# A change to a kernel

A Trainium2 kernel in raw Bass. Each change is traced through the code before it is run; then its result is given, and at the end why.

## The inputs

From the reference program:

~~~python
D_MODEL = 1024
BATCH = 1
SEQ = 256
DEPTH = 1
PLE_DIM = 256
EPS = 1e-6
SSD_HEADS = 16
SSD_HEAD_DIM = 64
SSD_INNER = SSD_HEADS * SSD_HEAD_DIM
SSD_GROUPS = 2
SSD_STATE = 64
SSD_CONV = 4
SSD_CHUNK = 128
SSD_CONV_CH = SSD_INNER + 2 * SSD_GROUPS * SSD_STATE
ATT_HEADS = 16
ATT_HEAD_DIM = 64
ATT_INNER = ATT_HEADS * ATT_HEAD_DIM
MOBA_BLOCK = 256
MOBA_TOPK = 3
MOBA_QCHUNK = 16
ROPE_THETA = 10000.0
IN_SPLITS = (SSD_INNER, SSD_CONV_CH, SSD_HEADS, ATT_INNER, ATT_INNER, ATT_INNER, D_MODEL, D_MODEL)
IN_WIDTH = 7440
N_GROUPS = 4
EXPERTS_PER_GROUP = 8
TOPK_IN_GROUP = 2
D_EXPERT = 256
CHUNK = 64
HEAD_SIZE = 64
D_RWKV = D_MODEL
N_RWKV_HEADS = D_RWKV // HEAD_SIZE
D_CONV = D_MODEL
CONV_WIDTH = 31
D_DECAY_LORA = 64
D_AAA_LORA = 64
D_GATE_LORA = 128
D_FF = 4 * D_MODEL
N_BRANCHES = 2
RMS_EPS = 1e-6
LN_EPS = 1e-5
GN_EPS = 64e-5
DECAY_OFFSET = 0.5
COL_RKV = 3 * D_RWKV
COL_GLU = 2 * D_CONV
COL_GATE = N_BRANCHES * D_MODEL
_drawn_inputs = setup_inputs
def setup_inputs(seed=0):
    out = dict(first_inputs(seed))
    for name, value in second_inputs(seed + 1).items():
        if name != "x":
            out[name + "_2"] = value
    return out
def setup_inputs(seed=0):
    import zlib
    import numpy as np
    out = dict(_drawn_inputs(seed))
    spreads = {}
    factors = {'b_router_group': 8.0,
     'b_router_expert': 3.037,
     'ple_norm_w': 5.988,
     'b_gate_2': 3.402,
     'aaa_a0_2': 4.016,
     'k_k_2': 47.617,
     'k_a_2': 3.591,
     'ln_x_g_2': 4.08,
     'ln_x_b_2': 8.0,
     'conv_b_2': 4.31,
     'conv_ln_g_2': 3.192,
     'conv_ln_b_2': 8.0,
     'norm_ff_g_2': 3.181}
    for name, (base, spread) in spreads.items():
        noise = np.random.default_rng([zlib.crc32(name.encode()), seed]).standard_normal(out[name].shape)
        drawn = base * np.exp(spread * noise) if base else spread * noise
        out[name] = __import__('jax').numpy.asarray(drawn.astype(out[name].dtype))
    for name, factor in factors.items():
        out[name] = (out[name] * factor).astype(out[name].dtype)
    return out
~~~

## The kernel

This version passes the check below. Parts that the changes do not touch are left out, as marked.

~~~python
import math
from contextlib import ExitStack
import numpy as np
import concourse.bass as bass
from concourse import mybir
F32 = mybir.dt.float32
F32R = mybir.dt.float32r
I32 = mybir.dt.int32
ALU = mybir.AluOpType
ACT = mybir.ActivationFunctionType
AX = mybir.AxisListType
ds = bass.ds
P = 128
SEQ = 256
NT = SEQ // P
D = 1024
KC = D // P
EPS = 1e-6
IN_W = 7440
IN_TW = 496
IN_T = IN_W // IN_TW
IN2_W = 7168
TW = 512
QF = 2 * TW
RING = 4
MOE_RING = 12
PROJ_RING = 6
C_Z, C_XBC, C_DT, C_Q, C_K, C_V, C_GS, C_GA = 0, 1024, 2304, 2320, 3344, 4368, 5392, 6416
NH, DH = 16, 64
# ... lines 30 to 32 left out
Q_IN = 0
# ... lines 34 to 36 left out
Q_MOE = Q_OUT + 8
N_EXP = 32
DE = 256
Q_PLE = Q_MOE + 6 * N_EXP
# ... lines 41 to 48 left out
CONST = {}
def constants():
    i = np.arange(P)
    parts = []
    def put(name, a):
        at = sum(x.shape[1] for x in parts)
        CONST[name] = (at, at + a.shape[1])
        parts.append(np.ascontiguousarray(a, dtype=np.float32))
# ... lines 57 to 79 left out
    return np.concatenate(parts, axis=1)
constants()
N_CONST = max(b for _, b in CONST.values())
class Order:
    def __init__(self, eng, sem):
        self.eng, self.sem, self.base, self.n = eng, sem, 0, 0
    def mark(self, ins):
        ins.then_inc(self.sem, 1)
        self.n += 1
    def settle(self):
        self.eng.wait_ge(self.sem, self.base + self.n)
    def step(self, ins):
        self.mark(ins)
        self.settle()
    def body(self, start, i, per):
        self.base, self.n = start + i * per, 0
    def after(self, start, times, per):
        assert self.n == per, (self.n, per)
        self.base, self.n = start + times * per, 0
    def count(self):
        return self.base + self.n
class Again:
    def __init__(self, sem, before):
        self.sem, self.before = sem, before
    def at(self, n):
        return self.sem, self.before + n
# ... lines 106 to 118 left out
    LOW_DONE.append(sum(split_by_vector(m) == split_by_vector(_n) for m in range(_n + 1)))
def at_turn(counts, n, i, per):
    if not per:
# ... lines 122 to 129 stand in the diff
        def sb(name, shape, dt=F32):
            return ctx.enter_context(nc.sbuf_tensor(name, shape, dt))
        def sem(name):
# ... lines 133 to 136 left out
        const = sb("const", [P, N_CONST])
        cols = sb("cols", [P, len(NORMS), KC])
        mul = sb("mul", [P, 3, KC])
        xres = sb("xres", [P, NT, D])
        t0h = sb("t0h", [P, KC, SEQ], F32R)
# ... lines 142 to 149 stand in the diff
        def con(name):
            a, b = CONST[name]
            return const[:, a:b]
        ident = con("ident")
        def carve(at, *shape):
            n = int(np.prod(shape))
            assert at + n <= WORK, (at, n)
            v = work[:, at:at + n]
            if len(shape) == 1:
# ... lines 159 to 164 stand in the diff
            if len(shape) == 1:
                return v
            names = "abcd"[:len(shape)]
            return v.rearrange(f"p ({' '.join(names)}) -> p {' '.join(names)}", **dict(zip(names, shape)))
# ... lines 169 to 173 left out
        consts_loaded = sem("consts_loaded")
        x_loaded, early_ready = sem("x_loaded"), sem("early_ready")
        vec_loaded = sem("vec_loaded")
        dve_order = sem("dve_order")
        pool_order = sem("pool_order")
        more_raw = proj[:, :, :].rearrange("p t n -> p (t n)")[:, 12232:12232 + (PROJ_RING - RING) * QF]
# ... lines 180 to 183 left out
                return work_raw[:, (s - PROJ_RING) * QF:(s - PROJ_RING + 1) * QF]
            return raw[:, s, :] if s < RING else more_raw[:, (s - RING) * QF:(s - RING + 1) * QF]
        def raw_event(n):
# ... lines 187 to 193 stand in the diff
                eng.wait_ge(lo_by_dve, LOW_DONE[n] + per * i)
            else:
                eng.wait_ge(lo_by_dve if split_by_vector(n) else lo_by_pool, at_turn(LOW_DONE, n, i, per))
        def load(sp, n, pairs, i=0, per=0):
            before = n - (MOE_RING if Q_MOE + RING <= n < Q_PLE else RING)
            if before >= 0:
                wait_low(sp, before, i, per)
            for dst, src in pairs:
                sp.dma_start(dst, src).then_inc(raw_event(n)[0], 16)
        def split_high(act, n, i=0, per=0, width=QF):
            s = n % RING
            full, loaded = raw_event(n)
            act.wait_ge(full, at_turn(RAW_DONE, n, i, per) + loaded)
            wait_from(act, quarter_done, n - RING + 1 + per * i)
            nc.scalar.activation(whi[:, s, 0:width], raw_of(n)[:, 0:width], ACT.Copy).then_inc(hi_ready, 1)
        def split_low(eng, n, i=0, per=0, width=QF):
            s = n % RING
            eng.wait_ge(hi_ready, n + 1 + per * i)
            ins = (nc.vector if split_by_vector(n) else nc.gpsimd).tensor_tensor(
                wlo[:, s, 0:width], raw_of(n)[:, 0:width], whi[:, s, 0:width].bitcast(F32), ALU.subtract)
            ins.then_inc(lo_by_dve if split_by_vector(n) else lo_by_pool, 1)
# ... lines 215 to 218 left out
        def pair_view(buf, n, width):
            return buf[:, n % RING, 0:2 * width].rearrange("p (k n) -> p k n", k=2)
        def wide_quarter(pe, n, q, dst, hi, lo, width=TW, i=0, per=0, begun=False):
            wait_low(pe, n, i, per)
            wh, wl = pair_view(whi, n, width), pair_view(wlo, n, width)
# ... lines 224 to 238 left out
        def load_square(sp, n, w, quarters=range(8), order="(k p) n -> p k n"):
# ... lines 240 to 243 left out
        def square_product(pe, n, hi, lo, waits, turn=None):
            for s, v in waits:
                pe.wait_ge(s, v)
            for c in range(2):
                for q in range(4):
                    if turn is not None and c == 0:
                        pe.wait_ge(*turn.done(2 * q + 2))
                    wide_quarter(pe, n + 4 * c + q, q, bank[2 * c:2 * c + 2], hi, lo)
        class Turn:
            turned = sem("turned")
            high = sem("turned_high")
            low = sem("turned_low")
            index = splits = 0
            def __init__(self, src, gain, hi, lo):
                self.src = src
                self.gain, self.hi, self.lo = gain, hi, lo
                self.banks, self.chunks = Turn.index * (KC // 2), Turn.splits * KC
                Turn.index += 1
                Turn.splits += hi is not None
            def written(self, banks=KC // 2):
                return self.turned, self.banks + banks
            def done(self, chunks=KC):
                return self.low, self.chunks + chunks
            def part(self, k):
                return bank[4 + k // 2][:, (k % 2) * SEQ:(k % 2) * SEQ + SEQ]
            def pe(self, pe, waits, banks=range(KC // 2)):
                for s, v in waits:
                    pe.wait_ge(s, v)
                for b in banks:
                    for kk in range(2):
                        for t in range(NT):
                            at = kk * SEQ + t * P
                            tr = nc.tensor.transpose(bank[4 + b][:, at:at + P], self.src[:, t, (2 * b + kk) * P:(2 * b + kk + 1) * P],
                                                     ident)
                    tr.then_inc(self.turned, 1)
            def act(self, act, used, chunks=range(KC)):
                wait_from(act, quarter_done, used)
                for k in chunks:
                    if k % 2 == 0:
                        act.wait_ge(*self.written(k // 2 + 1))
                    scale = 1.0 if self.gain is None else self.gain[:, k:k + 1]
                    nc.scalar.activation(self.hi[:, k, :], self.part(k), ACT.Copy if self.gain is None else ACT.Identity,
                                         scale=scale).then_inc(self.high, 1)
            def dve(self, dve, chunks=range(KC)):
                for k in chunks:
                    dve.wait_ge(self.high, self.chunks + 2 * (k // 2) + 2)
                    hi = self.hi[:, k, :].bitcast(F32)
                    if self.gain is None:
                        ins = nc.vector.tensor_tensor(self.lo[:, k, :], self.part(k), hi, ALU.subtract)
                    else:
                        ins = nc.vector.scalar_tensor_tensor(out=self.lo[:, k, :], in0=self.part(k),
                                                             scalar=self.gain[:, k:k + 1], in1=hi,
                                                             op0=ALU.mult, op1=ALU.subtract)
                    ins.then_inc(self.low, 1)
        def in_rows(v):
            return v.rearrange("p (f k) -> p f k", k=KC)
        def by_chunk(v):
# ... lines 301 to 315 stand in the diff
            def act_squares(self, act, part, ready):
                f = slice(part * D // self.parts, (part + 1) * D // self.parts)
                for t in range(NT):
                    act.wait_ge(*ready(t))
                    at = NT * part + t
                    nc.scalar.activation(self.xn[:, t, f], self.src[:, t, f], ACT.Square,
                                         accum_out=self.stat[:, at:at + 1]).then_inc(self.squared, 1)
            def act_root(self, act):
                act.wait_ge(self.mean, self.before + 1)
                nc.scalar.activation(self.stat[:, 0:NT], self.stat[:, 0:NT], ACT.Sqrt).then_inc(self.root, 1)
            def act(self, act, ready):
                self.act_table(act)
                for part in range(self.parts):
# ... lines 329 to 334 stand in the diff
                                                       ALU.add))
                nc.vector.tensor_scalar(self.stat[:, 0:NT], self.stat[:, 0:NT], 1.0 / D, EPS,
# ... lines 337 to 358 stand in the diff
        convT = carve(2048 + 2590, XCH, SEQ)
        xdt = carve(7198, NT, D)
        xdtd = carve(9246, D)
# ... lines 362 to 366 left out
        xs = proj[:, :, C_XBC:C_XBC + D]
        cwT = tiny(8, 50)
        dtb, alog, dsk = tiny(58, 16), tiny(74, 16), tiny(90, 16)
        s_raw, s_neg, s_exp, s_u = (tiny(106 + 32 * j, NT, 16) for j in range(4))
        dt, dA = tiny(234, NT, 16), tiny(266, NT, 16)
        ecum = tiny(298, NT, 16)
        edec = tiny(330, 16)
        acum = dif[:, 0, 0, 0:64].rearrange("p (t a h) -> p t a h", t=NT, a=2)
        rows = carve(13470, P)
        cum = carve(13598, NT, 2, 16)
        xbc_turned, xbc_copied = sem("xbc_turned"), sem("xbc_copied")
        taps_turned, taps_ready = sem("taps_turned"), sem("taps_ready")
        conv_done, conv_active = sem("conv_done"), sem("conv_active")
        x_back, x_split, cb_done = sem("x_back"), sem("x_split"), sem("cb_done")
# ... lines 381 to 390 left out
        turn_y = Turn(y, gain("ssd_norm_w"), t0h, t0l)
# ... lines 392 to 399 left out
        posf = tiny(0, NT)
        amax, asum = tiny(2, 4, 2), tiny(10, 2, 2, 2)
        posi = sb("posi", [P, NT], I32)
        pos_loaded = sem("pos_loaded")
        sin_arg, sin_done = sem("sin_arg"), sem("sin_done")
# ... lines 405 to 407 left out
        turn_att = Turn(yatt, None, t0h, t0l)
        merged = proj[:, :, C_GS:C_GS + D]
        att_merged = sem("att_merged")
        turn_m = Turn(merged, None, t0h, t0l)
        mixed = sem("mixed")
        PAIRS = NH // 2
# ... lines 414 to 442 stand in the diff
                act.dma_start(dst, row(A[name][0], NH)).then_inc(vec_loaded, 16)
# ... lines 444 to 450 stand in the diff
                    split_low(pool, q, j, 4, 2 * IN_TW)
            with pool.Fori(0, (Q_ATT + 4 - Q_SSD) // 4) as j:
                for q in range(4):
# ... lines 454 to 465 left out
            pool.wait_ge(*heads_gated.at(5))
            with pool.Fori(0, (Q_END - ahead) // 4) as j:
                for q in range(4):
# ... lines 469 to 479 stand in the diff
                tile(p)
                for part in between.get(p, ()):
                    part(pe)
                if 9 <= p < 13:
                    pe_sums(pe, p - 9)
                if 10 <= p < 14:
                    pe_diagonal(pe, p - 10)
# ... lines 487 to 500 stand in the diff
                    split_high(act, Q_IN + 4 * p + q, width=2 * IN_TW)
                evac(p - 1)
                for part in between.get(p - 1, ()):
                    part(act)
# ... lines 505 to 510 left out
        def pe_xbc(pe):
            pe.wait_ge(evac_in, NT * XBC_TILES)
            pe.wait_ge(vec_loaded, N_VEC)
            pe.wait_ge(*turn_a.done())
            for b in range(XCH // 2):
                if b == 4:
                    pe.wait_ge(xbc_copied, 1)
                for kk in range(2):
                    for t in range(NT):
                        c = C_XBC + (2 * b + kk) * P
                        tr = nc.tensor.transpose(bank[4 + b % 4][:, kk * SEQ + t * P:kk * SEQ + (t + 1) * P],
# ... lines 522 to 530 stand in the diff
                mm = nc.tensor.matmul(bank[6][:, 32 * t + 16:32 * t + 32], con("ones"), dA[:, t, :],
                                      start=True, stop=True)
# ... lines 533 to 539 stand in the diff
                    for c in range(4):
                        tr = nc.tensor.transpose(bank[4 + 2 * t + h][:, c * P:(c + 1) * P],
                                                 convT[:, 4 * h + c, t * P:(t + 1) * P], ident)
                    tr.then_inc(x_back, 1)
        def pe_cb(pe):
            pe.wait_ge(x_split, 2 * NT)
            nc.tensor.transpose(bank[4][:, 0:P], convT[:, 8, 0:P], ident)
# ... lines 547 to 551 left out
            mm.then_inc(cb_done, 1)
# ... lines 553 to 582 left out
        def dve_ssd(dve, order):
            dve.wait_ge(vec_loaded, N_VEC)
            dve.wait_ge(evac_in, NT * XBC_TILES)
            order.mark(nc.vector.memset(xbcT[:, :, 0:PAD], 0.0))
            order.step(nc.vector.tensor_tensor(s_raw, proj[:, :, C_DT:C_DT + NH],
                                               dtb.unsqueeze(1).to_broadcast([P, NT, NH]), ALU.add))
            nc.vector.scalar_tensor_tensor(out=s_neg, in0=s_raw, scalar=-1.0, in1=s_raw, op0=ALU.mult,
                                           op1=ALU.min).then_inc(dt_arg, 1)
            for b in range(XCH // 2):
# ... lines 592 to 601 stand in the diff
                    if w == 0:
                        order.mark(nc.vector.tensor_scalar(convT[:, c, :], xbcT[:, c, 0:SEQ], tap, None, ALU.mult))
                    else:
                        ins = nc.vector.scalar_tensor_tensor(out=convT[:, c, :], in0=xbcT[:, c, w:w + SEQ], scalar=tap,
                                                             in1=convT[:, c, :], op0=ALU.mult, op1=ALU.add)
                        if w < 3:
                            order.mark(ins)
                        else:
                            ins.then_inc(conv_done, 1)
# ... lines 611 to 629 left out
            for t in range(NT):
                for h in range(2):
                    dve.wait_ge(x_back, 2 * t + h + 1)
                    src = bank[4 + 2 * t + h]
# ... lines 634 to 638 left out
            dve.wait_ge(cb_done, 1)
# ... lines 640 to 663 left out
            def differences(q):
                for t in range(NT):
                    dve.wait_ge(abc_done, 2 * q + t + 1)
                    wait_from(dve, mt_ready, 2 * (q - 1) + t + 1)
                    for h in range(4):
                        e = 4 * q + h
                        ins = nc.vector.tensor_scalar(dif[:, t, h, :], bank[6 + t][:, h * P:(h + 1) * P],
# ... lines 671 to 673 left out
                    ins.then_inc(dif_ready, 1)
# ... lines 675 to 691 left out
            for t in range(NT):
                nc.vector.tensor_tensor(y[:, t, :], y[:, t, :], proj[:, t, C_Z:C_Z + D], ALU.mult).then_inc(y_gated, 1)
            dve.wait_ge(y_squared, 4)
            nc.vector.tensor_scalar(stat[:, 0:4], stat[:, 0:4], 1.0 / 512, EPS, ALU.mult, ALU.add).then_inc(y_mean, 1)
            dve.wait_ge(y_root, 1)
            order.step(nc.vector.reciprocal(stat[:, 0:4], stat[:, 0:4]))
            for t in range(NT):
                for g in range(2):
                    o = y[:, t, 512 * g:512 * g + 512]
                    nc.vector.tensor_scalar(o, o, stat[:, 2 * t + g:2 * t + g + 1], None, ALU.mult).then_inc(y_normed, 1)
# ... lines 702 to 709 left out
        def act_dt_exp(act):
            act.wait_ge(vec_loaded, N_VEC)
# ... lines 712 to 722 left out
        def act_z(act):
            act.wait_ge(evac_in, NT * Z_TILES)
            for t in range(NT):
                z = proj[:, t, C_Z:C_Z + D]
# ... lines 727 to 736 left out
        def act_squares(act):
            act.wait_ge(y_gated, NT)
            act.wait_ge(diag_done, 8)
            for t in range(NT):
                for g in range(2):
                    nc.scalar.activation(xdt[:, t, 512 * g:512 * g + 512], y[:, t, 512 * g:512 * g + 512], ACT.Square,
                                         accum_out=stat[:, 2 * t + g:2 * t + g + 1]).then_inc(y_squared, 1)
            act.wait_ge(y_mean, 1)
            nc.scalar.activation(stat[:, 0:4], stat[:, 0:4], ACT.Sqrt).then_inc(y_root, 1)
        def act_after_in(act):
            turn_y.act(act, Q_SSD)
            act.wait_ge(evac_in, NT * IN_T)
            for c in (C_GS, C_GA):
                for t in range(NT):
                    g = proj[:, t, c:c + D]
                    nc.scalar.activation(g, g, ACT.Sigmoid).then_inc(gate_active, 1)
            for q in range(4, 8):
                split_high(act, Q_SSD + q)
            for q in range(4):
# ... lines 756 to 761 stand in the diff
            order.settle()
            order.step(nc.vector.tensor_scalar(tr1, ang, 1.0 / TWO_PI, None, ALU.mult))
            order.step(nc.vector.tensor_scalar(tr1, tr1, 12582912.0, None, ALU.add))
# ... lines 765 to 776 left out
        def act_angles(act):
            act.wait_ge(sin_arg, 1)
            nc.scalar.activation(sinb, sinb, ACT.Sin).then_inc(sin_done, 1)
            nc.scalar.activation(cosb, cosb, ACT.Sin).then_inc(sin_done, 1)
        ATT_DVE, ATT_POOL = 14, 22
        def rotate(eng, ops, order, i):
            if isinstance(i, int) and i == 0:
                eng.wait_ge(sin_done, 2)
                eng.wait_ge(evac_in, NT * IN_T)
# ... lines 786 to 789 left out
            for x in range(2):
                for a, c in ((0, C_Q), (1, C_K)):
                    src = proj[:, :, ds(c + P * (2 * i + x), P)].rearrange("p t (h a d) -> p t h a d", h=2, a=2)
                    x1, x2 = src[:, :, :, 0, :], src[:, :, :, 1, :]
# ... lines 794 to 849 left out
        def act_attention(act):
            def copy_qk(i):
                for x in range(2):
                    act.wait_ge(qk_turned, 2 * i + x + 1)
                    nc.scalar.copy(qkT[x].rearrange("p a s -> p (a s)"), bank[6 + x][:, :]).then_inc(qk_copied, 1)
            def step(i, more=True):
                for z in range(4):
# ... lines 857 to 861 left out
                    nc.scalar.activation(sc[z][:, P:384], sc[z][:, P:384], ACT.Exp, bias=amax[:, z, 1:2],
                                         scale=DH ** -0.5, accum_out=asum[:, x, 1, h:h + 1]).then_inc(exped, 1)
                for z in range(4):
                    act.wait_ge(p_turned, 4 * i + z + 1)
                    nc.scalar.copy(pT[z], bank[2 + z][:, 0:384]).then_inc(p_copied, 1)
# ... lines 867 to 987 left out
        def gu_loads(sp, n, e, q, u=0, per=0):
# ... lines 989 to 994 left out
        def down_load(sp, n, e, c, u=0, per=0):
# ... lines 996 to 1020 left out
        def router_loads(act):
# ... lines 1022 to 1030 left out
            act.dma_start(fnw, row(A["final_norm_w"], D)).then_inc(emb_loaded.sem, 16)
        def act_router(act):
            act.wait_ge(router_loaded, 64)
            nc.scalar.activation(rwh[:, :, :], rw, ACT.Copy).then_inc(rw_high, 1)
# ... lines 1035 to 1039 left out
            nc.scalar.copy(logit_t, bank[2][0:36, 0:SEQ]).then_inc(logits_copied, 1)
# ... lines 1041 to 1043 left out
            nc.scalar.copy(emb_t.rearrange("p k s -> p (k s)"), bank[4][:, :]).then_inc(emb_copied, 1)
            def copy_ple(h):
                for t in range(NT):
                    act.wait_ge(*ple_done.at(2 * (1 - h) + t + 1))
                    nc.scalar.copy(ple[:, t, 512 * h:512 * h + 512], bank[4 + 2 * h + t][:, :]).then_inc(ple_copied, 1)
# ... lines 1049 to 1054 left out
        def pe_router(pe):
# ... lines 1056 to 1064 left out
            for k in range(KC):
                pe.wait_ge(*turn_e.done(k + 1))
# ... lines 1067 to 1102 left out
        def dve_router(dve, order):
# ... lines 1104 to 1143 left out
            for j in range(JOBS):
                for t in range(NT):
                    ins = nc.vector.tensor_scalar(pick[:, j, t, :], con("slot"), key[:, t, j:j + 1], None, ALU.is_equal)
                    if (j, t) != (JOBS - 1, NT - 1):
                        order.mark(ins)
            ins.then_inc(picked, 1)
# ... lines 1150 to 1191 left out
        def act_gather(act, J, par):
            act.wait_ge(xg_raw, 2 * J + 2)
            nc.scalar.activation(t0h[:, :, par * P:(par + 1) * P], xgf, ACT.Copy).then_inc(xg_high, 1)
        def dve_gather_low(dve, J, par):
            dve.wait_ge(xg_high, J + 1)
            s = slice(par * P, (par + 1) * P)
            nc.vector.tensor_tensor(t0l[:, :, s], xgf, t0h[:, :, s].bitcast(F32), ALU.subtract).then_inc(xg_low, 1)
# ... lines 1199 to 1279 left out
        def act_experts(act):
# ... lines 1281 to 1283 left out
            def high(E, e_par):
                act.wait_ge(hid_turned, E + 1)
                nc.scalar.activation(t1h[:, 2 * e_par:2 * e_par + 2, 0:P],
                                     bank[2][:, 0:2 * P].rearrange("p (c s) -> p c s", c=2),
                                     ACT.Copy).then_inc(hid_high, 1)
# ... lines 1289 to 1466 left out
        def dve_ple(dve, order):
            norm_p.dve(dve, order)
            turn_p.dve(dve)
            for h in range(2):
                for t in range(NT):
# ... lines 1472 to 1474 left out
                    nc.vector.tensor_tensor(xres[:, t, f], xres[:, t, f], sgate[:, t, f], ALU.add).then_inc(gate_used, 1)
# ... lines 1476 to 1487 left out
        shifted = [carve(1024 * b, NT, TW) for b in range(2)]
# ... lines 1489 to 1496 left out
        rowbuf = [carve(11248 + 512 * b, TW) for b in range(2)]
        gT, g2 = lay(14592, SEQ), carve(12272, D)
        st2 = tiny(0, 16)
        norm_g = RmsNorm(xres, xn, stat)
        turn_g = Turn(xn, gain("norm_mix_g_2"), t0h, t0l)
        row_loaded, shift_loaded = ([sem(f"{n}{b}") for b in range(2)] for n in ("row_loaded", "shift_loaded"))
        row_used = sem("row_used")
        evac2 = Again(evac_in, NT * IN_T)
        lora_loaded = Again(router_loaded, 64)
# ... lines 1506 to 1513 stand in the diff
        c_copied = Again(ple_copied, 4)
        c_mean = Again(y_mean, 1)
        c_squared = Again(y_squared, 2 * NT)
# ... lines 1517 to 1535 left out
        def sp_in2(sp):
            v = A["w_in_2"][0].rearrange("(p k) n -> p k n", k=KC)
            for p, c in enumerate(TILES2):
                for q in range(4):
                    n = Q_IN2 + 4 * p + q
                    load(sp, n, [(pair_view(raw, n, TW), v[:, 2 * q:2 * q + 2, c * TW:(c + 1) * TW])])
# ... lines 1542 to 1559 left out
        def lora_loads(act):
            act.wait_ge(*norm_f.ready())
            def ld(dst, src):
                act.dma_start(dst, src).then_inc(lora_loaded.sem, 16)
# ... lines 1564 to 1581 left out
        def pe_in2(pe):
            turn_g.pe(pe, [norm_g.ready(), (gate_used, 4)])
            pe.wait_ge(*turn_g.done())
# ... lines 1585 to 1605 left out
            def first_chunks():
# ... lines 1607 to 1609 left out
                tr.then_inc(taps2_turned.sem, 1)
# ... lines 1611 to 1657 left out
        def act_in2(act):
# ... lines 1659 to 1667 left out
            def evac(p):
# ... lines 1669 to 1679 left out
                else:
                    f = slice((p - RKV2) * TW, (p - RKV2 + 1) * TW)
                    for t in range(NT):
                        nc.scalar.copy(rkv[:, t, f], bank[b + t][:, :]).then_inc(evac2.sem, 1)
# ... lines 1684 to 1689 left out
            for p in range(1, 13):
# ... lines 1691 to 1706 left out
                if 8 <= p < 12:
                    for w in range(8 * (p - 8), min(8 * (p - 7), W2)):
                        nc.scalar.activation(tap_diag[:, w, :], ident, ACT.Copy,
                                             scale=taps2[:, w * K2 + K2 - 1:w * K2 + K2]).then_inc(diag_made, 1)
                if p == 9:
                    act.wait_ge(*state_decay_done.at(1))
                    nc.scalar.activation(sdec, bank[4][:, 0:KC], ACT.Exp, scale=-S_DECAY).then_inc(state_decay_ready.sem, 1)
                if p == 12:
# ... lines 1715 to 1717 left out
                    nc.scalar.activation(FIRST[0], cs, ACT.Exp, scale=-S_DECAY).then_inc(pexp.sem, 1)
                    nc.scalar.activation(FIRST[2], cs, ACT.Exp, scale=S_DECAY).then_inc(pexp.sem, 1)
# ... lines 1720 to 1723 left out
                    nc.scalar.activation(FIRST[1], FIRST[1], ACT.Exp, scale=-S_DECAY).then_inc(pexp.sem, 1)
# ... lines 1725 to 1749 left out
        def dve_in2(dve, order):
            norm_g.dve(dve, order)
            turn_g.dve(dve)
            dve.wait_ge(*norm_g.ready())
# ... lines 1754 to 1757 left out
            dve.wait_ge(*turn_g.done())
            nc.vector.tensor_tensor(hT, t0h[:, :, :].bitcast(F32), t0l[:, :, :].bitcast(F32), ALU.add).then_inc(xw_ready, 1)
# ... lines 1760 to 1779 left out
            dve.wait_ge(*taps2_turned.at(1))
            nc.vector.tensor_copy(taps2, bank[6][:, 0:2 * P]).then_inc(taps2_ready.sem, 1)
            copy_u(0)
            dve.wait_ge(*taps2_ready.at(1))
            def convolve(at, steps):
                for z in range(at, min(at + steps, W2 * len(CONV_SETS))):
# ... lines 1786 to 1788 left out
                    for c in CONV_SETS[z // W2]:
# ... lines 1790 to 1793 left out
                        else:
                            ins = nc.vector.scalar_tensor_tensor(out=cvT[:, c, :] if w == W2 - 1 else partial(c),
# ... lines 1796 to 1799 left out
                            else:
                                ins.then_inc(conv2_done.sem, 1)
# ... lines 1802 to 1819 left out
        def pe_conv_back(pe):
# ... lines 1821 to 1823 left out
            pe.wait_ge(*taps2_ready.at(1))
# ... lines 1825 to 1851 left out
        def act_conv(act):
            def high(b):
                act.wait_ge(*c_active.at(2 * b + 2))
                r = slice(2 * b, 2 * b + 2)
                nc.scalar.activation(conv_parts(b)[0][:, r, :], cvT[:, r, :], ACT.Copy).then_inc(c_high.sem, 1)
            for b in range(KC // 2):
                act.wait_ge(*turn_c.written(b + 1))
                for k in (2 * b, 2 * b + 1):
                    nc.scalar.activation(cvT[:, k, :], turn_c.part(k), ACT.Silu, scale=gain("conv_ln_g_2")[:, k:k + 1],
                                         bias=gain("conv_ln_b_2")[:, k:k + 1]).then_inc(c_active.sem, 1)
# ... lines 1862 to 1916 left out
        HALF = [slice(64 * a, 64 * a + 64) for a in range(2)]
# ... lines 1918 to 1959 left out
        def pe_heads(pe):
# ... lines 1961 to 2164 left out
            def output_gate(h):
                if h:
                    pe.wait_ge(*turn_h.done(4))
# ... lines 2168 to 2172 left out
            def last():
# ... lines 2174 to 2184 left out
                pe.wait_ge(*turn_h.done(2))
# ... lines 2186 to 2196 left out
                pe.wait_ge(*turn_h.done(4))
# ... lines 2198 to 2203 left out
                for j in range(4, 8):
                    if j % 2 == 0:
                        pe.wait_ge(*turn_h.done(j + 2))
# ... lines 2207 to 2212 left out
        def act_heads(act):
            def decays(p):
                act.wait_ge(cs_done, p + 1)
                cs = bank[4][:, 0:2 * P].rearrange("p (t s) -> p t s", t=NT)
                nc.scalar.activation(Rt, cs, ACT.Exp, scale=-S_DECAY).then_inc(pexp.sem, 1)
                nc.scalar.activation(Pi, cs, ACT.Exp, scale=S_DECAY).then_inc(pexp.sem, 1)
            def decays_before(p):
                act.wait_ge(pdiff, p + 1)
                nc.scalar.activation(At, At, ACT.Exp, scale=-S_DECAY).then_inc(pexp.sem, 1)
            def copy_ar(p, c):
                act.wait_ge(*hturned.at(2 * p + 1))
                nc.scalar.copy(AR[c].rearrange("p t a s -> p (t a s)"), bank[5][:, :]).then_inc(ft_copied.sem, 1)
            def copy_bk(p):
                act.wait_ge(*hturned.at(2 * p + 2))
                nc.scalar.copy(BK.rearrange("p a t s -> p (a t s)"), bank[4][:, :]).then_inc(ft_copied.sem, 1)
            def grown(p, b, lev):
                for g in range(2):
                    r = slice(2 * g, 2 * g + 2)
                    act.wait_ge(x_made, 2 * (LEV - 1) * p + 2 * lev + g - 1)
                    if lev < LEV - 1:
                        new = bank[2 + g][:, 0:2 * P].rearrange("p (a u s) -> p a u s", a=2, u=2)
                        nc.scalar.copy(halves(Xm[:, r, :], lev)[0], halves(new[:, 0], lev)[0]).then_inc(xm_copied.sem, 1)
                        nc.scalar.copy(halves(XD[b][:, r, :], lev)[1], halves(new[:, 1], lev)[1]).then_inc(xt_copied, 1)
# ... lines 2236 to 2238 left out
            def diagonal(p, b):
                act.wait_ge(xt_copied, XT_COPIES * p + 2 * (LEV - 2))
                for r in HALF:
                    nc.scalar.copy(XT[b][r, :, r], XD[b][r, :, :]).then_inc(xt_copied, 1)
# ... lines 2243 to 2245 left out
            def copy_u(p, t):
                act.wait_ge(*u_made.at(2 * p + t + 1))
                nc.scalar.copy(Uo[:, t, :], bank[6][:, P:2 * P]).then_inc(uo_copied, 1)
# ... lines 2249 to 2283 left out
            def first():
# ... lines 2285 to 2288 left out
                for t in range(NT):
                    nc.scalar.activation(gates[:, t, 3 * TW:4 * TW], bank[2 + t][:, :], ACT.Sigmoid).then_inc(evac2.sem, 1)
# ... lines 2291 to 2327 left out
        def dve_heads(dve, order):
# ... lines 2329 to 2384 left out
            def mask(p, lev):
                for g in range(2):
                    dve.wait_ge(y_made, 2 * LEV * p + 2 * lev + g + 1)
                    y = bank[g][:, 0:P].rearrange("p (u s) -> p u s", u=2)
                    if lev == LEV - 1:
                        ins = nc.vector.tensor_copy(Ym[HALF[1], 2 * g:2 * g + 2, :], y[HALF[1]])
                    else:
                        ins = nc.vector.tensor_tensor((Xm if lev == 0 else Ym)[:, 2 * g:2 * g + 2, :], y,
                                                      con(f"level{lev}").unsqueeze(1).to_broadcast([P, 2, 64]), ALU.mult)
                    ins.then_inc(y_masked.sem, 1)
# ... lines 2395 to 2546 left out
        def pe_out2(pe):
# ... lines 2548 to 2550 left out
            pe.wait_ge(*turn_f.done())
# ... lines 2552 to 2611 left out
        def act_out2(act):
# ... lines 2613 to 2635 left out
            def high(j):
                for b in range(2):
                    act.wait_ge(*ff_turned.at(2 * j + b + 1))
                    nc.scalar.activation(t1h[:, 2 * b:2 * b + 2, :], bank[2 + b][:, :].rearrange("p (c s) -> p c s", c=2),
                                         ACT.Copy).then_inc(ff_high.sem, 1)
# ... lines 2641 to 2657 left out
        def dve_out2(dve, order):
            for c in range(2):
                dve.wait_ge(quarter_done, Q_RWKV + c + 7)
                for t in range(NT):
                    o = merged2[:, t, c * TW:(c + 1) * TW]
                    order.step(nc.vector.tensor_tensor(o, o, bank[2 * c + t][:, :], ALU.mult))
                    nc.vector.tensor_tensor(o, o, gates[:, t, D + c * TW:D + (c + 1) * TW], ALU.add).then_inc(merged2_ready.sem, 1)
# ... lines 2665 to 2683 left out
            for h in range(2):
                for t in range(NT):
                    o = xres[:, t, 512 * h:512 * h + 512]
# ... lines 2687 to 2692 left out
        def _(sp):
# ... lines 2694 to 2699 left out
            for t in range(NT):
                sp.wait_ge(*norm_l.ready(t + 1))
                sp.dma_start(out[t * P:(t + 1) * P, :], xres[:, t, :]).then_inc(out_done, 16)
            sp.wait_ge(out_done, 16 * NT)
        @block.gpsimd
        def _(pool):
            pool_stream(pool)
# ... lines 2707 to 2718 stand in the diff
            act_router(act)
            act_experts(act)
            act_overflow(act)
# ... lines 2722 to 2724 left out
            act_heads(act)
            act_out2(act)
        @block.vector
# ... lines 2728 to 2736 stand in the diff
            dve_experts(dve)
            dve_overflow(dve)
            dve_ple(dve, order)
# ... lines 2740 to 2754 left out
def kernel(**inputs):
# ... lines 2756 to 2760 left out
    given["const"] = constants()
    for name, a in given.items():
        arrays["in_" + name] = a
        views[name] = nc.dram_tensor("in_" + name, a.shape, mybir.dt.from_np(a.dtype), kind="ExternalInput").ap()
# ... lines 2765 to 2768 left out
~~~

## The check

Each version is built for the chip and then run in the instruction-level simulator with its race detector on. The run must end, and the outputs must be finite and agree with the reference within bounds. A version can fail by a data race, a semaphore race, a deadlock, NaN or inf, wrong values, a read of memory that it has not written, or a refusal by the build. The simulator fills memory that was never written with NaN and refuses most reads of bytes that still belong to an earlier tile.

## Change 1, to the kernel above

~~~diff
--- before.py
+++ after.py
@@ -122,8 +122,10 @@
         return counts[n]
     span = JOB if per < JOB and JOB % per == 0 and n + JOB < Q_PLE and n >= Q_MOE - PROJ_RING else per
     return counts[n] + (counts[n + span] - counts[n]) * per // span * i
-NORMS = ["attn_norm_w", "moe_norm_w", "ple_norm_w", "ssd_norm_w", "norm_mix_g_2", "norm_ff_g_2",
-         "conv_ln_g_2", "conv_ln_b_2"]
+BY_ROW = ["attn_norm_w", "moe_norm_w", "ple_norm_w", "norm_mix_g_2", "norm_ff_g_2", "conv_ln_g_2", "conv_ln_b_2"]
+BY_CHUNK = ["ssd_norm_w"]
+NORMS = BY_ROW + BY_CHUNK
+TURNED = 50 + KC * len(BY_CHUNK)
 def build(nc, A, out):
     ctx = ExitStack()
     with ctx:
@@ -142,8 +144,10 @@
         t0l = sb("t0l", [P, KC, SEQ], F32R)
         t1h = sb("t1h", [P, 4, SEQ], F32R)
         t1l = sb("t1l", [P, 4, SEQ], F32R)
+        proj_at = nc.sbuf_base
         proj = sb("proj", [P, NT, IN_W])
         WORK = 14320
+        work_at = nc.sbuf_base
         work = sb("work", [P, WORK])
         small = sb("small", [P, 360])
         bank = [ctx.enter_context(nc.psum_tensor(f"bank{b}", [P, 512], F32)) for b in range(8)]
@@ -159,6 +163,8 @@
                 return v
             names = "abcd"[:len(shape)]
             return v.rearrange(f"p ({' '.join(names)}) -> p {' '.join(names)}", **dict(zip(names, shape)))
+        def rounded_over(base, name, at, *shape):
+            return nc.alloc_sbuf_tensor_at(name, [P, *shape], F32R, offset=base + 4 * at)
         def tiny(at, *shape):
             n = int(np.prod(shape))
             v = small[:, at:at + n]
@@ -187,7 +193,7 @@
             s = slot(n)
             if s < PROJ_RING:
                 return raw_full[s], 0
-            return ((x_loaded, 16), (consts_loaded, 32), (vec_loaded, N_VEC), (sin_done, 2), (cb_done, 1),
+            return ((x_loaded, 16), (consts_loaded, 48), (vec_loaded, N_VEC), (sin_done, 2), (cb_done, 1),
                     (x_split, 2 * NT))[s - PROJ_RING]
         def wait_low(eng, n, i=0, per=0):
             if Q_MOE - 2 <= n < Q_PLE:
@@ -301,15 +307,17 @@
             return v.rearrange("p (k f) -> p f k", k=KC)
         class RmsNorm:
             squared, mean, root, normed = sem("rms_squared"), sem("rms_mean"), sem("rms_root"), sem("rms_normed")
-            index = squares = 0
-            def __init__(self, src, xn, stat, parts=1):
+            index = squares = whole = 0
+            def __init__(self, src, xn, stat, parts=1, scales=True):
                 self.src, self.xn, self.stat, self.parts = src, xn, stat, parts
                 self.before = RmsNorm.index
                 RmsNorm.index += 1
                 RmsNorm.squares += NT * parts
+                self.scaled_before = RmsNorm.whole
+                RmsNorm.whole += scales
                 self.all_squared = RmsNorm.squares
             def ready(self, tiles=NT):
-                return self.normed, NT * self.before + tiles
+                return self.normed, NT * self.scaled_before + tiles
             def act_table(self, act):
                 nc.scalar.activation(early[:, self.before:self.before + 1],
                                      ident[:, 0:1] if self.before else early[:, 0:1], ACT.Sqrt)
@@ -329,6 +337,17 @@
                     self.act_squares(act, part, lambda t: ready(part, t))
                 self.act_root(act)
             def dve(self, dve, order, gain=None):
+                self.dve_factor(dve, order)
+                for t in range(NT):
+                    if gain is None:
+                        ins = nc.vector.tensor_scalar(by_chunk(self.xn[:, t, :]), in_rows(self.src[:, t, :]),
+                                                      self.stat[:, t:t + 1], None, ALU.mult)
+                    else:
+                        ins = nc.vector.scalar_tensor_tensor(out=self.src[:, t, :], in0=self.src[:, t, :],
+                                                             scalar=self.stat[:, t:t + 1], in1=gain, op0=ALU.mult,
+                                                             op1=ALU.mult)
+                    ins.then_inc(self.normed, 1)
+            def dve_factor(self, dve, order):
                 dve.wait_ge(self.squared, self.all_squared)
                 if self.parts == 2:
                     order.step(nc.vector.tensor_tensor(self.stat[:, 0:NT], self.stat[:, 0:NT], self.stat[:, NT:2 * NT],
@@ -337,22 +356,14 @@
                                         ALU.mult, ALU.add).then_inc(self.mean, 1)
                 dve.wait_ge(self.root, self.before + 1)
                 order.step(nc.vector.reciprocal(self.stat[:, 0:NT], self.stat[:, 0:NT]))
-                for t in range(NT):
-                    if gain is None:
-                        ins = nc.vector.tensor_scalar(by_chunk(self.xn[:, t, :]), in_rows(self.src[:, t, :]),
-                                                      self.stat[:, t:t + 1], None, ALU.mult)
-                    else:
-                        ins = nc.vector.scalar_tensor_tensor(out=self.src[:, t, :], in0=self.src[:, t, :],
-                                                             scalar=self.stat[:, t:t + 1], in1=gain, op0=ALU.mult,
-                                                             op1=ALU.mult)
-                    ins.then_inc(self.normed, 1)
         def gain(name):
             return cols[:, NORMS.index(name), :]
         xn = carve(0, NT, D)
         stat = tiny(0, 8)
         early = tiny(346, 10)
-        norm_a = RmsNorm(xres, xn, stat)
-        turn_a = Turn(xn, gain("attn_norm_w"), t0h, t0l)
+        norm_a = RmsNorm(xres, xn, stat, scales=False)
+        turn_a = Turn(xres, gain("attn_norm_w"), t0h, t0l)
+        xfactor = tiny(356, NT)
         evac_in = sem("evac_in")
         y = carve(0, NT, D)
         xbcT = carve(2048, XCH, PAD + SEQ)
@@ -414,29 +425,31 @@
         TILES1 = [2, 3, 4, 0, 1] + list(range(5, IN_T))
         XBC_TILES, Z_TILES = 3, 5
         def in_views(q, j):
-            v = A["w_in"][0].rearrange("(p k) n -> p k n", k=KC)
+            v = A["w_in"][0].rearrange("(k p) n -> p k n", k=KC)
             return v[:, 2 * q:2 * q + 2, IN_TW * j:IN_TW * (j + 1)]
         def sp_block1(sp):
-            sp.dma_start(xres[:, :, :], A["x"][0].rearrange("(t p) n -> p t n", p=P)).then_inc(x_loaded, 16)
+            v = A["x"][0].rearrange("(t p) n -> p t n", p=P)
+            sp.dma_start(xres[:, :, 0:TW], v[:, :, 0:TW]).then_inc(x_loaded, 16)
             for p, j in enumerate(TILES1):
                 for q in range(4):
                     n = Q_IN + 4 * p + q
                     load(sp, n, [(pair_view(raw, n, IN_TW), in_views(q, j))])
+                    if n == Q_IN:
+                        sp.dma_start(xres[:, :, TW:D], v[:, :, TW:D]).then_inc(vec_loaded, 16)
             load_square(sp, Q_SSD, A["w_ssd_out"][0])
             load_square(sp, Q_ATT, A["w_attn_out"][0])
             load_square(sp, Q_OUT, A["w_out"][0])
         def row(ap, n):
             return ap.rearrange("(a n) -> a n", a=1).to_broadcast([P, n])
         def act_loads(act):
-            act.dma_start(const[:, :], A["const"]).then_inc(consts_loaded, 16)
-            act.dma_start(cols[:, 0, :], A[NORMS[0]][0].rearrange("(p k) -> p k", k=KC)).then_inc(consts_loaded, 16)
+            act.dma_start(const[:, 0:P], A["const"][:, 0:P]).then_inc(consts_loaded, 16)
+            act.dma_start(rows[96:96 + KC, :], A[NORMS[0]][0].rearrange("(k p) -> k p", k=KC)).then_inc(consts_loaded, 16)
         def act_vectors(act):
-            for j, name in enumerate(NORMS[1:]):
-                if name == "ssd_norm_w":
-                    with nc.allow_non_contiguous_dma(reason="one gain per partition and chunk"):
-                        act.dma_start(cols[:, 1 + j, :], A[name][0].rearrange("(k p) -> p k", k=KC)).then_inc(vec_loaded, 16)
-                else:
-                    act.dma_start(cols[:, 1 + j, :], A[name][0].rearrange("(p k) -> p k", k=KC)).then_inc(vec_loaded, 16)
+            for j, name in enumerate(BY_ROW[1:]):
+                act.dma_start(cols[:, 1 + j, :], A[name][0].rearrange("(p k) -> p k", k=KC)).then_inc(vec_loaded, 16)
+            for j, name in enumerate(BY_CHUNK):
+                v = A[name] if name == "final_norm_w" else A[name][0]
+                act.dma_start(rows[50 + KC * j:50 + KC * (j + 1), :], v.rearrange("(k p) -> k p", k=KC)).then_inc(vec_loaded, 16)
             act.dma_start(rows[0:40, :], A["conv_w"][0].rearrange("w (k p) -> (w k) p", p=P)).then_inc(vec_loaded, 16)
             act.dma_start(rows[40:50, :], A["conv_b"][0].rearrange("(k p) -> k p", p=P)).then_inc(vec_loaded, 16)
             for dst, name in ((dtb, "dt_bias"), (alog, "a_log"), (dsk, "d_skip")):
@@ -444,7 +457,7 @@
             act.dma_start(mul[:, :, :], A["mu_lora_2"][0].rearrange("a (p k) -> p a k", k=KC)).then_inc(vec_loaded, 16)
             with nc.allow_non_contiguous_dma(reason="256 positions, one per partition"):
                 act.dma_start(posi[:, :], A["positions"][0].rearrange("(t p) -> p t", p=P)).then_inc(pos_loaded, 16)
-        N_VEC = 16 * (len(NORMS) + 5)
+        N_VEC = 16 * (len(NORMS) + 6)
         def pool_stream(pool):
             with pool.Fori(0, IN_T) as j:
                 for q in range(4):
@@ -469,11 +482,14 @@
                     split_low(pool, ahead + q, j, 4)
         def pe_in(pe):
             pe.wait_ge(consts_loaded, 32)
-            turn_a.pe(pe, [norm_a.ready()])
-            pe.wait_ge(*turn_a.done())
+            nc.tensor.transpose(bank[0][:, 0:KC], rows[96:96 + KC, :], ident[96:96 + KC, 96:96 + KC]).then_inc(taps_turned, 1)
+            turn_a.pe(pe, [(x_loaded, 16)], (0, 1))
+            turn_a.pe(pe, [(vec_loaded, 16)], (2, 3))
             def tile(p):
                 wait_from(pe, evac_in, NT * (p - 1))
                 for q in range(4):
+                    if p == 0:
+                        pe.wait_ge(*turn_a.done(2 * q + 2))
                     wide_quarter(pe, Q_IN + 4 * p + q, q, bank[2 * (p % 2):2 * (p % 2) + 2], t0h, t0l, IN_TW)
             between = {3: [pe_xbc], 6: [pe_sums_of_decay, pe_x_back], 7: [pe_cb], 8: [pe_state], 9: [pe_off]}
             for p in range(IN_T):
@@ -487,14 +503,26 @@
             turn_y.pe(pe, [(y_normed, 4)])
             square_product(pe, Q_SSD, t0h, t0l, [(evac_in, NT * IN_T)], turn_y)
         def act_in(act):
+            split_high(act, Q_IN, width=2 * IN_TW)
+            act.wait_ge(taps_ready, 1)
+            turn_a.act(act, 0, range(4))
+            split_high(act, Q_IN + 1, width=2 * IN_TW)
+            turn_a.act(act, 0, range(4, KC))
             for q in range(2, 4):
                 split_high(act, Q_IN + q, width=2 * IN_TW)
+            act.wait_ge(consts_loaded, 32)
+            act.dma_start(const[:, P:N_CONST], A["const"][:, P:N_CONST]).then_inc(consts_loaded, 16)
             act_vectors(act)
+            act.wait_ge(early_ready, 1)
+            norm_a.act(act, lambda part, t: (x_loaded, 16))
             def evac(p):
                 act.wait_ge(quarter_done, Q_IN + 4 * p + 4)
+                if p == 0:
+                    act.wait_ge(early_ready, 2)
                 c = IN_TW * TILES1[p]
                 for t in range(NT):
-                    nc.scalar.copy(proj[:, t, c:c + IN_TW], bank[2 * (p % 2) + t][:, 0:IN_TW]).then_inc(evac_in, 1)
+                    nc.scalar.activation(proj[:, t, c:c + IN_TW], bank[2 * (p % 2) + t][:, 0:IN_TW], ACT.Copy,
+                                         scale=xfactor[:, t:t + 1]).then_inc(evac_in, 1)
             between = {3: [act_dt_exp], 5: [act_dt_ln, act_conv_silu], 6: [act_z], 7: [act_decays], 8: [act_angles], 13: [act_squares]}
             for p in range(1, IN_T):
                 for q in range(4):
@@ -522,9 +550,10 @@
                                                  proj[:, t, c:c + P], ident)
                 tr.then_inc(xbc_turned, 1)
             pe.wait_ge(xbc_copied, 2)
-            nc.tensor.transpose(bank[5][:, 0:50], rows[0:50, :], ident[0:50, 0:50]).then_inc(taps_turned, 1)
+            nc.tensor.transpose(bank[5][:, 0:TURNED], rows[0:TURNED, :], ident[0:TURNED, 0:TURNED]).then_inc(taps_turned, 1)
         def pe_sums_of_decay(pe):
             pe.wait_ge(dA_ready, 1)
+            pe.wait_ge(consts_loaded, 48)
             pe.wait_ge(xbc_copied, XCH // 2)
             for t in range(NT):
                 nc.tensor.matmul(bank[6][:, 32 * t:32 * t + 16], con("tri"), dA[:, t, :], start=True, stop=True)
@@ -533,7 +562,7 @@
             mm.then_inc(cum_done, 1)
         def pe_x_back(pe):
             pe.wait_ge(conv_active, XCH)
-            pe.wait_ge(taps_ready, 1)
+            pe.wait_ge(taps_ready, 2)
             pe.wait_ge(cum_ready, 1)
             for t in range(NT):
                 for h in range(2):
@@ -592,10 +621,12 @@
                 dve.wait_ge(xbc_turned, b + 1)
                 src = bank[4 + b % 4][:, :].rearrange("p (k s) -> p k s", k=2)
                 nc.vector.tensor_copy(xbcT[:, 2 * b:2 * b + 2, PAD:PAD + SEQ], src).then_inc(xbc_copied, 1)
-            dve.wait_ge(taps_turned, 1)
+            dve.wait_ge(taps_turned, 2)
+            order.mark(nc.vector.tensor_copy(cols[:, len(BY_ROW):len(NORMS), :].rearrange("p a k -> p (a k)"),
+                                             bank[5][:, 50:TURNED]))
             nc.vector.tensor_copy(cwT, bank[5][:, 0:50]).then_inc(taps_ready, 1)
             dve.wait_ge(xbc_copied, XCH // 2)
-            dve.wait_ge(taps_ready, 1)
+            dve.wait_ge(taps_ready, 2)
             for w in range(4):
                 for c in range(XCH):
                     tap = cwT[:, w * XCH + c:w * XCH + c + 1]
@@ -756,6 +787,7 @@
                 split_high(act, Q_ATT + q)
         def dve_angles(dve, order):
             dve.wait_ge(pos_loaded, 16)
+            dve.wait_ge(consts_loaded, 48)
             order.step(nc.vector.tensor_copy(posf, posi[:, :]))
             for t in range(NT):
                 order.mark(nc.vector.tensor_scalar(ang[:, t, :], con("freq"), posf[:, t:t + 1], None, ALU.mult))
@@ -1506,8 +1538,8 @@
         glu_ready = Again(y_gated, NT)
         u_turned = Again(xbc_turned, XCH // 2)
         u_copied = Again(xbc_copied, XCH // 2)
-        taps2_turned = Again(taps_turned, 1)
-        taps2_ready = Again(taps_ready, 1)
+        taps2_turned = Again(taps_turned, 2)
+        taps2_ready = Again(taps_ready, 2)
         conv2_done = Again(conv_done, XCH)
         c_var = sem("c_var")
         c_back = Again(x_back, 2 * NT)
@@ -2707,12 +2739,6 @@
         @block.scalar
         def _(act):
             act_loads(act)
-            act.wait_ge(early_ready, 1)
-            norm_a.act(act, lambda part, t: (x_loaded, 16))
-            for q in range(2):
-                split_high(act, Q_IN + q, width=2 * IN_TW)
-            act.wait_ge(consts_loaded, 32)
-            turn_a.act(act, 0)
             act_in(act)
             act_attention(act)
             router_loads(act)
@@ -2728,9 +2754,12 @@
         def _(dve):
             order = Order(dve, dve_order)
             nc.vector.memset(early, 1.0).then_inc(early_ready, 1)
-            norm_a.dve(dve, order)
-            dve.wait_ge(consts_loaded, 32)
+            dve.wait_ge(taps_turned, 1)
+            nc.vector.tensor_copy(cols[:, 0, :], bank[0][:, 0:KC]).then_inc(taps_ready, 1)
+            dve.wait_ge(taps_ready, 1)
             turn_a.dve(dve)
+            norm_a.dve_factor(dve, order)
+            nc.vector.tensor_copy(xfactor, stat[:, 0:NT]).then_inc(early_ready, 1)
             dve_ssd(dve, order)
             dve_attention(dve, order)
             dve_router(dve, order)
~~~

### Trace

1. Hunks in order.
 - NORMS is split into BY_ROW (7) and BY_CHUNK (1), and TURNED = 58.
 - `nc.sbuf_base` is read twice, and a helper `rounded_over` is added.
 - The raw event on consts_loaded goes to 48.
 - RmsNorm gains `scales`, `scaled_before` and `dve_factor`. turn_a now takes xres. xfactor = small 356..357.
 - w_in is read "(k p)". xres is loaded in halves (x_loaded, vec_loaded). const is loaded in two parts. The attn gain goes to rows[96:104] and the ssd gain to rows[50:58]. N_VEC is +6.
 - pe_in transposes the gain into bank 0. act_in interleaves splits and turns, then the norm, and evac is scaled.
 - taps_turned and taps_ready counts become 2, with waits for 48 added.
 - The act and dve prologues are rewritten.

2. Mathematics. Before, xn = x*r with r per token, permuted by `by_chunk` so that chunk k, partition p held feature 8p+k. Now xres is transposed straight, so chunk k, partition p holds feature 128k+p. The weight view `"(k p) n -> p k n"` and the gain view `"(k p) -> k p"` give the same 128k+p. r is left out of the operand and returns in evac as `scale=xfactor[:, t:t + 1]`. The banks have tokens on partitions, t per bank, so the factor is the right one for each row. evac serves every p, with c from TILES1; the call for the last p is in left-out lines. Layout and scaling agree.

3. Is ACT.Copy with a [P,1] scale legal? The Trainium skill's page "ScalarE: Activation LUTs" gives scale as an immediate or a per-partition pointer. The untouched tap_diag line also uses Copy with an AP scale. Bank source and SBUF destination are ordinary.

4. vec_loaded total: 6 BY_ROW + 1 BY_CHUNK + conv_w + conv_b + 3 + mul = 13, plus the xres half = 14. N_VEC = 16*(8+6) = 16*14. Equal.
 Can the PE wait `(vec_loaded, 16)` be met by another DMA? The other 13 are issued in act_vectors, after `turn_a.act(act, 0, range(4, KC))`. There k=6 waits for turned >= 4, which PE signals only after its wait for vec_loaded 16. No mixture is possible.

5. consts_loaded: act_loads gives two DMAs (32). The third is issued after `act.wait_ge(consts_loaded, 32)`, so it cannot fill PE's wait for 32; 48 is the full count. Who reads const beyond column 127? pe_sums_of_decay waits for 48, and pe_sums follows it on PE. dve_angles waits for 48. Vector readers after cb_done inherit the order through PE. Early ident readers need columns 0..127 to be ident; the `put` order is left out, so this stays an assumption. The raw event moved to 48, which matches.

6. Gain transpose. `rows[96:96 + KC, :]` has 8 partitions starting at 96, a legal row position, and the identity operand starts at 96 too. Output is [128, 8] in bank 0. rows is work 13470..13597, and its load is in the 32 that PE waits for. Bank 0 is next written by tile(0), which waits for turn_a.done(2). The Vector reaches that low only after `dve.wait_ge(taps_ready, 1)`, so the copy out of bank 0 is complete. No collision, and no two row tiles are in flight in the bank.

7. Turn of a. PE: banks 4 and 5 after x_loaded 16 (columns 0..511 = chunks 0..3), banks 6 and 7 after the second half. Right halves. ACT waits for taps_ready 1 before reading cols[:,0], and DVE does also. DVE waits for high 2, 4, 6, 8, so ACT has left each bank. tile(0) quarter q waits for low 2q+2 and uses chunks 2q and 2q+1. Low implies high for the same chunk.

8. Deadlock walk. ACT: split 0, highs 0..3, split 1, highs 4..7, splits 2, 3, const and vector DMAs, norm, split 4 (needs quarter_done 1), later evac(0). SP: x half, Q_IN, x half, Q_IN+1.. with its first ring wait at the fifth load, met by Pool after high 0. DVE: memset, copy, eight lows, then squared 2, mean, root, reciprocal, xfactor. ACT's squares need only x and early_ready 1, its root needs mean, and evac(0) needs early_ready 2. PE tile(0) needs none of the norm. The chain is acyclic.

9. norm_a reads all of xres under `(x_loaded, 16)`, which covers only half of it. Is the other half ordered? ACT passed turned 4 beforehand, after PE's vec_loaded wait. Closed. It writes its squares into xn, work 0..2047; y uses those bytes later, after DVE has waited for squared 2. The early_ready second increment comes after ACT has gone through its wait for 1, since DVE waits for root first.

10. normed: norm_a no longer increments it, and whole += 0 makes the next norm start at base 0. The squared base keeps its count in squares, and the mean and root bases keep index counting. A left-out user of norm_a.ready() on which the next norm depends would hang; none is printed after the change.

11. xfactor is read from stat after `order.step(reciprocal)`, so the read-after-write is settled. small 356..357 lies past early (346..355) and inside 360. Left-out tiny uses cannot be checked.

12. Second taps. PE waits for xbc_copied 2, then writes bank 5 columns 0..57 from rows[0:58], whose loads are under N_VEC. DVE waits for taps_turned 2 and copies columns 50..57 to cols[:,7:8], 8 elements, matching ssd_norm_w at index 7, then the 50 taps. The first copy carries only the order mark. PE overwrites bank 5 after taps_ready 2, and the Vector queue is strict FIFO; the conv_active wait follows later Vector work too. cols[:,7] is first read by turn_y after y_normed, behind an order.step that counts the mark. taps2 bases are moved to 2.

13. `rounded_over` is never called in printed lines. `nc.sbuf_base` must exist as an attribute; the Trainium skill does not say. Buffers do not grow.

14. Forecast: no fault found. The riskiest new access is ACT's read of the second xres half under x_loaded, closed by the turned >= 4 wait behind PE's `(vec_loaded, 16)`. Residual risk lies in the const order, the sbuf_base attribute and the left-out lines. A pass is expected.

Verdict before the run: it passes the check (chance of passing: 84 in 100).

### Result

The version passed the check. It also gave the right result on a Trainium2 chip.

## Why change 1 passed

A near version deadlocked:

~~~text
DeadlockException: Deadlock detected!
simulate(): machine quiescent with 26 timeline(s) still parked — deadlock:
  core 0 I-1365: parked on SemWait { wait: SyncWait { sync_type: semaphore, id: 106, ant_name: Some("hi_ready"), wait_mode: sem_ge_reg, wait_value: None, wait_reg: Some("Pool_tmp_1362") }, receive_overhead_ns: 35 }
  core 0 I-2013: parked on SemWait { wait: SyncWait { sync_type: semaphore, id: 116, ant_name: Some("turned"), wait_mode: sem_ge_imm, wait_value: Some(17), wait_reg: None }, receive_overhead_ns: 8 }
[cut]
~~~

From that version to this one:

~~~diff
--- before.py
+++ after.py
@@ -308,13 +308,15 @@
         class RmsNorm:
             squared, mean, root, normed = sem("rms_squared"), sem("rms_mean"), sem("rms_root"), sem("rms_normed")
-            index = squares = 0
-            def __init__(self, src, xn, stat, parts=1):
+            index = squares = whole = 0
+            def __init__(self, src, xn, stat, parts=1, scales=True):
                 self.src, self.xn, self.stat, self.parts = src, xn, stat, parts
                 self.before = RmsNorm.index
                 RmsNorm.index += 1
                 RmsNorm.squares += NT * parts
+                self.scaled_before = RmsNorm.whole
+                RmsNorm.whole += scales
                 self.all_squared = RmsNorm.squares
             def ready(self, tiles=NT):
-                return self.normed, NT * self.before + tiles
+                return self.normed, NT * self.scaled_before + tiles
             def act_table(self, act):
                 nc.scalar.activation(early[:, self.before:self.before + 1],
@@ -360,5 +362,5 @@
         stat = tiny(0, 8)
         early = tiny(346, 10)
-        norm_a = RmsNorm(xres, xn, stat)
+        norm_a = RmsNorm(xres, xn, stat, scales=False)
         turn_a = Turn(xres, gain("attn_norm_w"), t0h, t0l)
         xfactor = tiny(356, NT)
~~~

`norm_a` no longer scales rows. It runs only `norm_a.dve_factor(dve, order)`, so it adds nothing to `normed`, while every later norm waits on that same running count. `self.scaled_before = RmsNorm.whole`, with `scales=False` for `norm_a`, starts the next norm at base 0. Its `ready()` then asks for 2, the two increments that its own `dve` gives. `index` and `squares` still count `norm_a`, which is right because it still raises `squared`, `mean` and `root`.

The near version kept `return self.normed, NT * self.before + tiles`. The second norm would then ask for 2 * 1 + 2 = 4, with only 2 ever signalled.

The message fits. The turns of a, y, att and m account for 4 * 4 = 16 increments of `turned`, so `turned` at 17 is the first bank of the fifth turn. Its wait stands in `Turn.act`. The PE side of that turn likely stood at the norm's `ready()`; its call is left out, but `norm_g.ready()` is used in that way. The Pool wait on `hi_ready` is likely a consequence, since ACT makes the high parts. The rule comes from the code: a wait's base must equal the increments that earlier users really make.

The trace in hindsight. The forecast was right. Step 10 decided it: "whole += 0 makes the next norm start at base 0" is the repair that the near version lacks, though the closing step ranked the read of the second `xres` half as the greater risk. Recounted: `N_VEC` is 16 * 14, with 13 DMAs in `act_vectors` and one from SP; ring split 4 needs `quarter_done` 1; `TURNED` is 58. The result settles the doubts of steps 5, 10, 11 and 13 as far as this run goes: the identity in the first 128 columns of `const`, left-out users of `norm_a.ready()` and of `small`, and `nc.sbuf_base`. Those four steps, and the last call of `evac` in step 2, rested on left-out lines or an assumption.

To carry over. When one user of a shared running semaphore stops signalling it, recount the base of each later wait on that semaphore, and keep separate counts for the semaphores that this user still raises.
